# A change to a kernel

A Trainium2 kernel in raw Bass. Each change is traced through the code before it is run; then its result is given, and at the end why.

## The inputs

From the reference program:

~~~python
D_MODEL = 1024
BATCH = 1
SEQ = 1024
DEPTH = 1
D_MIX = D_MODEL
D_CONV = D_MIX // 2
CONV_GROUPS = 8
CONV_WIDTH = 31
D_HGRN = D_MIX - D_CONV
HGRN_HEADS = 4
HGRN_HEAD_DIM = D_HGRN // HGRN_HEADS
HGRN_CHUNK = 64
D_IN = 2 * D_CONV + 4 * D_HGRN
PEER_HEADS = 8
PEER_KEY_DIM = 256
PEER_N_KEYS = 128
PEER_N_EXPERTS = PEER_N_KEYS * PEER_N_KEYS
PEER_TOPK = 16
PEER_BLOCK = 128
EPS = 1e-6
kernel_name = "hybrid_conv_hgrn2_peer_block"
_drawn_inputs = setup_inputs
def setup_inputs(seed: int = 0) -> dict:
    key = jax.random.key(seed)
    ks = jax.random.split(key, 16)
    f32 = jnp.float32
    nrm = lambda k, shp, sc: jax.random.normal(k, shp, f32) * sc
    return {
        "x": jax.random.normal(ks[0], (BATCH, SEQ, D_MODEL), f32),
        "norm_mix_g": 1.0 + nrm(ks[1], (DEPTH, D_MODEL), 0.02),
        "w_in": nrm(ks[2], (DEPTH, D_MODEL, D_IN), D_MODEL ** -0.5),
        "conv_w": nrm(ks[3], (DEPTH, CONV_WIDTH, D_CONV), CONV_WIDTH ** -0.5),
        "conv_b": nrm(ks[4], (DEPTH, D_CONV), 0.02),
        "conv_norm_g": 1.0 + nrm(ks[5], (DEPTH, D_CONV), 0.02),
        "conv_norm_b": nrm(ks[6], (DEPTH, D_CONV), 0.02),
        "hgrn_lb_logits": nrm(ks[7], (DEPTH + 1, D_HGRN), 0.1),
        "hgrn_norm_g": 1.0 + nrm(ks[8], (DEPTH, D_HGRN), 0.02),
        "w_out": nrm(ks[9], (DEPTH, D_MIX, D_MODEL), D_MIX ** -0.5),
        "norm_ffn_g": 1.0 + nrm(ks[10], (DEPTH, D_MODEL), 0.02),
        "peer_w_query": nrm(ks[11], (DEPTH, D_MODEL, PEER_HEADS * PEER_KEY_DIM), D_MODEL ** -0.5),
        "peer_sub_keys": nrm(ks[12], (DEPTH, PEER_HEADS, 2, PEER_N_KEYS, PEER_KEY_DIM // 2),
                             (PEER_KEY_DIM // 2) ** -0.5),
        "peer_u": nrm(ks[13], (DEPTH, PEER_N_EXPERTS, D_MODEL), D_MODEL ** -0.5),
        "peer_v": nrm(ks[14], (DEPTH, PEER_N_EXPERTS, D_MODEL), 0.5),
        "final_norm_g": 1.0 + nrm(ks[15], (D_MODEL,), 0.02),
    }
def setup_inputs(seed=0):
    import zlib
    import numpy as np
    out = dict(_drawn_inputs(seed))
    spreads = {}
    factors = {}
    for name, (base, spread) in spreads.items():
        noise = np.random.default_rng([zlib.crc32(name.encode()), seed]).standard_normal(out[name].shape)
        drawn = base * np.exp(spread * noise) if base else spread * noise
        out[name] = __import__('jax').numpy.asarray(drawn.astype(out[name].dtype))
    for name, factor in factors.items():
        out[name] = (out[name] * factor).astype(out[name].dtype)
    return out
~~~

## The kernel

This version passes the check below. Parts that the changes do not touch are left out, as marked.

~~~python
from contextlib import ExitStack
import concourse.bass as bass
from concourse import mybir
from concourse.bass import IndirectOffsetOnAxis, ds
P = 128
T = 1024
D = 1024
TB = T // P
KC = D // P
HALF = 512
NH = T // HALF
CG = 4
TAPS = 31
PAD = TAPS - 1
# ... lines 15 to 18 left out
HP = 2 * HEADS
NK = 128
TOPK = 16
SEL = HEADS * TOPK
GATHERED = 2
# ... lines 24 to 30 left out
NSTAT = 16
# ... lines 32 to 57 left out
class Ring:
# ... lines 59 to 65 left out
    def high(self, act, s, turn):
        act.wait_ge(self.w_in[s], 16 * turn + 16)
        act.activation(self.wh[:, s, :], self.wf[:, s, :], ACT.Copy, scale=WS)
        act.activation(self.wf[:, s, :], self.wf[:, s, :], ACT.Copy, scale=WS).then_inc(self.w_hi, 1)
    def low(self, pool, s, item):
        pool.wait_ge(self.w_hi, item + (self.base + 1))
        pool.tensor_tensor(self.wl[:, s, :], self.wf[:, s, :], self.wh[:, s, :], ALU.subtract).then_inc(self.w_lo, 1)
# ... lines 73 to 88 left out
class NormSplit:
    def __init__(self, done, turn, src, scaled, small, psum, banks, ident, gain, xh, xl):
        self.first = TB * turn
        self.src, self.scaled, self.psum, self.banks = src, scaled, psum, banks
        self.ident, self.gain, self.xh, self.xl = ident, gain, xh, xl
        self.ss, self.ms, self.rms, self.rstd = (small[:, TB * i:TB * (i + 1)] for i in range(4))
# ... lines 95 to 97 left out
    def signals(sems):
        return [sems(f"norm_{n}") for n in ("sq", "ms", "rms", "rstd", "scaled", "tp", "hi", "lo")]
    def out(self, t, u):
        return slice(4 * u, 4 * u + 4), slice(t * P, (t + 1) * P)
# ... lines 102 to 111 left out
    def high(self, act, t):
        for u in range(2):
            k, cols = self.out(t, u)
            act.wait_ge(self.tp_done, 2 * (self.first + t) + u + 1)
            act.activation(self.xh[:, k, cols], self.bank(t, u).rearrange("p (k n) -> p k n", k=4),
                           ACT.Copy).then_inc(self.hi_ok, 1)
# ... lines 118 to 121 left out
    def scale(self, dve, t):
        dve.wait_ge(self.rms_done, self.first + t + 1)
        dve.reciprocal(self.rstd[:, t:t + 1], self.rms[:, t:t + 1]).then_inc(self.rstd_done, 1)
        dve.wait_ge(self.rstd_done, self.first + t + 1)
        dve.scalar_tensor_tensor(out=self.scaled[:, t % 3, :], in0=self.src[:, t, :], scalar=self.rstd[:, t:t + 1],
                                 in1=self.gain, op0=ALU.mult, op1=ALU.mult).then_inc(self.scaled_done, 1)
    def low(self, dve, t):
        for u in range(2):
            k, cols = self.out(t, u)
            dve.wait_ge(self.hi_ok, 2 * (self.first + t) + u + 1)
            dve.tensor_tensor(self.xl[:, k, cols], self.bank(t, u).rearrange("p (k n) -> p k n", k=4),
                              self.xh[:, k, cols], ALU.subtract).then_inc(self.lo_ok, 1)
# ... lines 134 to 145 left out
def hybrid_block(nc, x, const_f, const_b, const_m, const_e, params, mix_g, ffn_g, w_stream, w_v, w_out, w_q,
                 keys, u_t, u_rows, v_t, final_g, out, gates, acts, normed):
    top = ExitStack()
    with top:
        def sb(ctx, name, shape, dt):
            return ctx.enter_context(nc.sbuf_tensor(name, shape, dt))
        def sems(name):
            return top.enter_context(nc.semaphore(name))
        psum = top.enter_context(nc.psum_tensor("psum", [P, 8, HALF], F32))
# ... lines 155 to 164 left out
        region_y = sb(top, "region_y", [P, 8, T], F32)
        region_x = sb(top, "region_x", [P, 8, T], F32)
        def param(name):
            return par[:, PAR[name][0]:PAR[name][1]]
        const_in = sems("const_in")
        with nc.Block() as blk:
            @blk.sync
            def _(sp):
                sp.dma_start(cf[:, :], const_f).then_inc(const_in, 16)
                sp.dma_start(par[:, :], params).then_inc(const_in, 16)
                sp.wait_ge(const_in, 32)
# ... lines 176 to 179 left out
        with ExitStack() as outer:
            region_k = sb(outer, "region_k", [P, 8, T], F32)
            region_w = sb(outer, "region_w", [P, 8, T], F32)
            with ExitStack() as ctx:
                shared = mixer(nc, ctx, sb, sems, norms, psum, x, x_in, gain_in, mix_g, small, region_x, region_y, region_k, region_w, ident, group_mean,
                               stat, const_b, const_m, param, lbs, ring_in, w_stream, w_v, w_out, acts)
                project_out(nc, ctx, sb, sems, norms, psum, region_x, region_y, region_k, region_w, shared, param, const_e,
                            acts, ident, stat, x, x_in, gain_in, const_in, ffn_g, small, normed, ring_q, q_mm, w_q)
        h_acc = region_x
        xh, xl = halves(region_y)
        rows = sb(top, "rows", [P, GATHERED, 2 * SEL], I32)
# ... lines 191 to 193 left out
        share = sb(top, "share", [P, 3 * T], F32)
# ... lines 195 to 197 left out
        with ExitStack() as ctx:
            select_and_activate(nc, ctx, sb, sems, psum, scores, ident, iota16, const_b, xh, xl, ring_u, u_t,
                                gates, acts, rows, row_gate, dot, normed, u_rows, head)
        with ExitStack() as ctx:
            combine(nc, ctx, sb, sems, psum, h_acc, region_y, buffers, u_rows, v_t, normed, rows, row_gate,
                    dot, small, final_g, out, head)
class Head:
# ... lines 205 to 207 left out
        at = flat.shape[1] - 4 * size
        self.vh = flat[:, 0:at].bitcast(BF16).rearrange("p (s c n) -> p s c n", s=2, c=CPG)
        self.gt = flat[:, at:at + 2 * size].rearrange("p (s b c t) -> p s b c t", s=2, c=CPG, t=GT)
        self.at = flat[:, at + 2 * size:at + 4 * size].rearrange("p (s c n) -> p s c n", s=2, c=CPG)
# ... lines 212 to 227 left out
    def high_weight(self, act, c):
        act.wait_ge(self.w_ok, c + 1)
        act.activation(self.w_first[0][:, c, :], self.at[:, 0, c, :], ACT.Copy).then_inc(self.w_hi, 1)
    def low_weight(self, pool, c):
        pool.wait_ge(self.w_hi, c + 1)
        pool.tensor_tensor(self.w_first[1][:, c, :], self.at[:, 0, c, :], self.w_first[0][:, c, :],
                           ALU.subtract).then_inc(self.w_lo, 1)
# ... lines 235 to 240 left out
    def load_piece(self, sp, g, i):
        n = TD // GT // PIECES
        b = slice(i * n, (i + 1) * n)
# ... lines 244 to 249 left out
def mixer(nc, ctx, sb, sems, norms, psum, x, x_in, gain_in, mix_g, small, region_x, y, region_k, region_w, ident, group_mean, stat, const_b, const_m,
# ... lines 251 to 258 left out
    glu = sb(ctx, "glu", [P, CG, PAD + T], F32)
    gte = sb(ctx, "gte", [P, CG, T], F32)
    restart = sb(ctx, "restart", [P, T], BF16)
# ... lines 262 to 294 left out
    in_glu = glu[:, :, :].rearrange("p c n -> p (c n)")[:, 0:8 * CG * P].rearrange(
# ... lines 296 to 308 left out
    def gate_half(n):
        c, h = divmod(n, NH)
        return G[0] + c // 2, c % 2, c, slice(h * HALF, (h + 1) * HALF)
    def unit(buf, n):
        c, h = divmod(n, NH)
        return buf[:, c, h * HALF:(h + 1) * HALF]
# ... lines 315 to 325 left out
    with nc.Block() as blk:
        @blk.sync
        def _(sp):
# ... lines 329 to 348 left out
            def put(j):
                sp.wait_ge(wo_lo, j + 1)
                sp.dma_start(stash[j, :, 0:HALF], wo_h[:, j % 2, :].bitcast(F32)).then_inc(wo_out[j % 2], 16)
                sp.dma_start(stash[KC + j, :, 0:HALF], wo_l[:, j % 2, :].bitcast(F32)).then_inc(wo_out[j % 2], 16)
# ... lines 353 to 368 left out
        def _(pe):
            begin(pe, proj)
            def first_turn(s, h, start, end):
                b, cols = 2 * s + h, slice(h * HALF, (h + 1) * HALF)
# ... lines 373 to 376 left out
                for k in range(start, end):
                    row = slice(k * P, (k + 1) * P)
# ... lines 379 to 383 left out
            def turns(first, end, before_v, skip=0):
                with pe.Fori(first, end) as turn:
                    for s in range(2):
                        pe.wait_ge(w_lo, BASE + item(turn, s, before_v) + 1)
                        for h in range(NH):
                            b = 2 * s + h
                            cols = slice(h * HALF, (h + 1) * HALF)
                            pe.wait_ge(proj_out[b], BASE + skip + turn)
                            for k in range(KC):
                                row = slice(k * P, (k + 1) * P)
# ... lines 394 to 413 left out
            for t in range(TB):
                a, cols = psum[:, t % 4, :], slice(t * P, (t + 1) * P)
# ... lines 416 to 427 left out
            def gate_part(n, first, end):
# ... lines 429 to 433 left out
                for k in range(first, end):
                    row = slice(k * P, (k + 1) * P)
# ... lines 436 to 441 left out
            for n in range(TB):
# ... lines 443 to 467 left out
                for c in range(2):
                    r = slice(c * CHUNK, (c + 1) * CHUNK)
# ... lines 470 to 490 left out
        def _(act):
# ... lines 492 to 503 left out
            def forget(ps, c, h):
                act.activation(logf[:, ds(c, 1), h * HALF:(h + 1) * HALF], ps, ACT.Sigmoid, scale=BACK)
                return act.activation(key[:, ds(c, 1), h * HALF:(h + 1) * HALF], ps, ACT.Sigmoid, scale=-BACK)
            def gate(ps, c, h):
                return act.activation(glu[:, ds(c, 1), PAD + h * HALF:PAD + (h + 1) * HALF], ps, ACT.Sigmoid,
                                      scale=BACK)
            def silu_to(buf):
                return lambda ps, c, h: act.activation(buf[:, ds(c, 1), h * HALF:(h + 1) * HALF], ps, ACT.Silu,
# ... lines 512 to 528 left out
            for j in range(V_ITEMS):
                act.wait_ge(w_in[j % 2], 16 * (BEFORE_V + j // 2) + 16)
                act.activation(wvh[:, 2 * j:2 * j + 2, :], wf[:, j % 2, :].rearrange("p (a n) -> p a n", a=2),
                               ACT.Copy, scale=WS)
                act.activation(wf[:, j % 2, :], wf[:, j % 2, :], ACT.Copy, scale=WS).then_inc(w_hi, 1)
# ... lines 534 to 536 left out
            for t in range(TB):
                act.wait_ge(proj[t % 4], BASE + F[1] + t // 4 + 1)
                act.activation(val[:, t, :], psum[:, t % 4, :], ACT.Copy, scale=BACK).then_inc(proj_out[t % 4], 1)
# ... lines 540 to 542 left out
                act.activation(wo_h[:, t % 2, :], wo_raw[:, t % 2, :], ACT.Copy, scale=WS)
                act.activation(wo_raw[:, t % 2, :], wo_raw[:, t % 2, :], ACT.Copy, scale=WS).then_inc(wo_hi, 1)
# ... lines 545 to 553 left out
            def outputs(n):
                act.wait_ge(o_mm, BASE + 2 * n + 2)
                act.activation(y[:, 4:8, ds(n * P, P)], bank(5), ACT.Copy)
                act.activation(logf[:, :, ds(n * P, P)], bank(5), ACT.Square).then_inc(o_ok, 1)
            def centered(n):
                act.wait_ge(c_mm, n + 1)
                act.activation(unit(y, n), psum[:, C_BANK, :], ACT.Copy)
                act.wait_ge(k_mul, BASE + n * (LV + 2) + 1)
                act.activation(key[:, :, ds(n * P, P)], bank(C_BANK), ACT.Square).then_inc(c_ok, 1)
            def gates(n):
                _, _, c, cols = gate_half(n)
                act.wait_ge(g_mm, n + 1)
                act.activation(gte[:, c, cols], psum[:, G_BANK, :], ACT.Copy, scale=BACK).then_inc(g_out, 1)
            def decays(n, first):
# ... lines 568 to 585 left out
                act.activation(k_end_t, bank(2), ACT.Copy).then_inc(kt_ok, 1)
# ... lines 587 to 597 left out
        def _(pool):
# ... lines 599 to 601 left out
            pool.memset(glu[:, :, 0:PAD], 0.0).then_inc(pad_ok, 1)
            pool.dma_start(restart[:, :], const_b[:, P * 8:P * 8 + T]).then_inc(restart_in, 16)
# ... lines 604 to 608 left out
            for j in range(V_ITEMS):
                pool.wait_ge(w_hi, BASE + V_FIRST + j + 1)
                pool.tensor_tensor(wvl[:, 2 * j:2 * j + 2, :], wf[:, j % 2, :].rearrange("p (a n) -> p a n", a=2),
                                   wvh[:, 2 * j:2 * j + 2, :], ALU.subtract).then_inc(w_lo, 1)
# ... lines 613 to 615 left out
            for j in range(KC):
                pool.wait_ge(wo_hi, j + 1)
                pool.tensor_tensor(wo_l[:, j % 2, :], wo_raw[:, j % 2, :], wo_h[:, j % 2, :],
                                   ALU.subtract).then_inc(wo_lo, 1)
# ... lines 620 to 657 left out
        def _(dve):
            begin(dve, [lb_step, conv])
            dve.tensor_tensor(group_mean, ident, group_mean, ALU.subtract)
# ... lines 661 to 663 left out
            dve.tensor_tensor(tmp[1], l0, tmp[0], ALU.subtract).then_inc(lb_step, 1)
            dve.tensor_tensor(tmp[4], l1, tmp[0], ALU.subtract).then_inc(lb_step, 1)
# ... lines 666 to 681 left out
            def gated(pair, s):
                turn = AS[pair]
                for h in range(NH):
# ... lines 685 to 687 left out
                    a = glu[:, 2 * pair + s, PAD + h * HALF:PAD + (h + 1) * HALF]
# ... lines 689 to 693 left out
            def taps(pair, start, end):
                first = pair * 2 * TAPS
                with dve.Fori(start, end) as tap:
                    for i in range(2):
                        c = 2 * pair + i
                        dve.wait_ge(conv, BASE + 2 * tap + (first + i - 1))
                        dve.scalar_tensor_tensor(out=total(c), in0=glu[:, c, ds(tap, T)],
# ... lines 701 to 705 left out
            for pair in range(CG // 2):
# ... lines 707 to 709 left out
                for i in range(2):
# ... lines 711 to 713 left out
                    dve.tensor_scalar(total(c), glu[:, c, 0:T], cw[:, c * TAPS:c * TAPS + 1], cbias[:, c:c + 1],
# ... lines 715 to 723 left out
                for i in range(2):
                    c = 2 * pair + i
                    dve.wait_ge(conv, BASE + first + 2 * PAD + i - 1)
                    dve.scalar_tensor_tensor(out=y[:, c, :], in0=glu[:, c, PAD:PAD + T],
                                             scalar=cw[:, c * TAPS + PAD:c * TAPS + PAD + 1], in1=total(c),
                                             op0=ALU.mult, op1=ALU.add).then_inc(conv, 1)
            dve.wait_ge(restart_in, 16)
            for c in range(CG):
                dve.wait_ge(ln_ok, BASE + c + 1)
                dve.tensor_tensor_scan(logf[:, c, :], restart[:, :], logf[:, c, :], 0.0, ALU.mult,
                                       ALU.add).then_inc(conv, 1)
            begin(dve, [init, x_sub, q_mul, sc_ok, s_ok])
            def exponents(n):
                b_blk = logf[:, :, ds(n * P, P)]
                if not (isinstance(n, int) and n == 0):
                    dve.wait_ge(sc_mm, BASE + n * (LV + 1))
                for l in range(LV):
                    hs = CHUNK >> (l + 1)
                    bs = seg(b_blk, 2 * hs)
                    ref = bs[:, :, :, hs - 1:hs].to_broadcast([P, CG, P // (2 * hs), 2 * hs])
                    dve.tensor_tensor(seg(lev[l], 2 * hs), bs, ref, ALU.subtract).then_inc(x_sub, 1)
                if not (isinstance(n, int) and n == 0):
                    dve.wait_ge(kt_mm, BASE + n)
                bs = seg(b_blk, CHUNK)
                dve.tensor_tensor(seg(k_end, CHUNK), bs,
                                  bs[:, :, :, CHUNK - 1:CHUNK].to_broadcast([P, CG, P // CHUNK, CHUNK]),
                                  ALU.subtract).then_inc(x_sub, 1)
            def intra(n):
                q_blk = qry[:, :, ds(n * P, P)]
                for l in range(LV):
                    hs = CHUNK >> (l + 1)
                    dve.wait_ge(x_exp, BASE + n * (LV + 3) + (l + 1))
                    a = seg(lev[l], 2 * hs)[:, :, :, hs:2 * hs]
                    dve.tensor_tensor(a, a, seg(q_blk, 2 * hs)[:, :, :, hs:2 * hs], ALU.mult).then_inc(q_mul, 1)
                dve.wait_ge(x_exp, BASE + n * (LV + 3) + (LV + 2))
                dve.tensor_tensor(q_beg, q_beg, q_blk, ALU.mult).then_inc(q_mul, 1)
                dve.wait_ge(o_mm, BASE + 2 * n)
                for l in range(LV + 1):
                    dve.wait_ge(sc_mm, BASE + n * (LV + 1) + (l + 1))
                    dve.wait_ge(sc_ok, BASE + n * (LV + 1) + l)
                    dve.memset(decay[:, 0:1, 2:3], 0.0)
                    mask = cm[:, l * P:(l + 1) * P].rearrange("p (a t) -> p a t", a=1).to_broadcast([P, CG, P])
                    dve.copy_predicated(att, mask, bank(SCORE[l % NS])).then_inc(sc_ok, 1)
            def states(n):
                for c in range(2):
                    dve.wait_ge(u_mm, BASE + 2 * n + (c + 1))
                    dve.wait_ge(s_ok, BASE + 2 * n + c)
                    if c == 0:
                        dve.wait_ge(x_exp, BASE + n * (LV + 3) + (LV + 3))
                    else:
                        dve.wait_ge(o_mm, BASE + 2 * n + 1)
                    for hh in range(CG):
                        last = dve.scalar_tensor_tensor(out=state[1 - c][:, hh, :], in0=state[c][:, hh, :],
                                                        scalar=decay[:, hh, c:c + 1], in1=bank(3 + c)[:, hh, :],
                                                        op0=ALU.mult, op1=ALU.add)
                    last.then_inc(s_ok, 1)
            dve.wait_ge(conv, BASE + CG * TAPS + CG)
            exponents(0)
            dve.wait_ge(wo_lo, KC)
            for i in range(2):
                dve.wait_ge(wo_out[i], 32 * (KC // 2))
            dve.memset(att, 0.0)
            dve.memset(state[0], 0.0).then_inc(init, 1)
            dve.wait_ge(init, BASE + 1)
            dve.wait_ge(masks_in, 16)
            for b in range(4):
                dve.wait_ge(proj_out[b], BASE + G[0] + V_TURNS)
            with dve.Fori(0, TB - 1) as n:
                intra(n)
                exponents(n + 1)
                states(n)
            intra(TB - 1)
            states(TB - 1)
    return glu, gte, hg_flat, spare, hgrn_gain, wo_in
def project_out(nc, ctx, sb, sems, norms, psum, region_x, y, region_k, region_w, shared, param, const_e, stash, ident, stat,
                x, x_in, gain_in, const_in, ffn_g, small, normed, ring, q_mm, w_q):
    glu, gte, hg_flat, spare, hgrn_gain, wo_in = shared
    h_acc = region_x
    xh, xl = halves(y)
    yh, yl = halves(region_k)
    oh, ol = halves(region_w)
    sq_hgrn, sq_conv = region_k[:, 0:CG, :], region_k[:, CG:2 * CG, :]
    scaled = hg_flat[:, :].rearrange("p (s n) -> p s n", s=3)
# ... lines 807 to 812 stand in the diff
         "mm", "h_ok", "normed_out"))
    n = NormSplit(norms, 1, h_acc, scaled, small, psum, (0, 1, 2, 3), ident, gain, xh, xl)
    ORDER = [*range(CG, 2 * CG), *range(CG)]
    UNITS = [(c, h) for h in range(NH) for c in ORDER]
    PER_HALF = len(ORDER)
    def at(buf, unit):
        c, h = unit
        return buf[:, c, h * HALF:(h + 1) * HALF]
    def squares(c, h):
        if c >= CG:
            return at(sq_hgrn, (c - CG, h))
        u = NH * c + h
        return sq_conv[:, :, u * P:(u + 1) * P]
    def place(i):
        return sum(c >= CG for c, _ in UNITS[:i]), sum(c < CG for c, _ in UNITS[:i])
# ... lines 828 to 834 stand in the diff
                    sp.dma_start(part[:, k, :].bitcast(F32), stash[first + k.start:first + k.stop, :, 0:HALF].rearrange(
                        "j p n -> p j n")).then_inc(wo_in[i], 16)
            for i in range(TB // 2):
                load_pair(sp, h_acc, x, x_in, i)
                if i == 0:
                    sp.dma_start(gain, ffn_g).then_inc(gain_in, 16)
            ring.first_load(sp, w_q)
            for t in range(GATHERED):
                sp.wait_ge(n.scaled_done, n.first + t + 1)
                sp.dma_start(normed[t, :, :], scaled[:, t, :]).then_inc(normed_out, 16)
            sp.wait_ge(normed_out, 16 * GATHERED)
        @blk.tensor
        def _(pe):
            def stats(h, start, end):
                for c in range(start, end):
                    last = pe.matmul(psum[0:NSTAT, 6 + h, :], stat[:, c * NSTAT:(c + 1) * NSTAT], squares(c, h),
                                     start=(c == 0), stop=(c == 2 * CG - 1))
                if end == 2 * CG:
                    last.then_inc(stat_mm, 1)
            def spreads(start, end):
                for i in range(start, end):
                    c, h = UNITS[i]
# ... lines 857 to 864 stand in the diff
                if start == 0:
                    begin(pe, [q_mm], FOUR)
                    pe.wait_ge(ring.w_lo, FOUR + 1)
                    pe.wait_ge(n.lo_ok, 2 * (n.first + TB // 2))
                    pe.wait_ge(h_ok, 2 * TB - 3)
                a = psum[:, EARLY_BANK, :]
                for k in range(start, end):
                    row = slice(k * P, (k + 1) * P)
                    pe.matmul(a, ring.wh[:, 0, row], xh[:, k, 0:HALF], start=(k == 0), stop=False)
                    pe.matmul(a, ring.wh[:, 0, row], xl[:, k, 0:HALF], start=False, stop=False)
# ... lines 875 to 881 stand in the diff
            for i in range(2):
                pe.wait_ge(wo_in[i], 16 * (KC // 2) + 16 * 2)
            for t in range(TB):
                half = t // (TB // NH)
                rows = slice(t * P, (t + 1) * P)
                pe.wait_ge(low_dve, (half + 1) * CG)
                pe.wait_ge(low_pool, (half + 1) * CG)
                for h in range(2):
                    i = 2 * t + h
                    cols = slice(h * HALF, (h + 1) * HALF)
                    a = psum[:, 4 + i % 4, :]
                    if i == 2:
                        pe.wait_ge(root_ok, NH)
                    if i >= 4:
                        pe.wait_ge(h_ok, i - 3)
                    for k in range(KC):
                        pe.matmul(a, yh[:, k, rows], oh[:, k, cols], start=(k == 0), stop=False)
                        pe.matmul(a, yh[:, k, rows], ol[:, k, cols], start=False, stop=False)
                        last = pe.matmul(a, yl[:, k, rows], oh[:, k, cols], start=False, stop=(k == KC - 1))
                    last.then_inc(o_mm, 1)
                    if t == 0:
                        spreads(PER_HALF + 4 * h, PER_HALF + 4 * h + 4)
                if t == 1:
                    pe.wait_ge(scaled_ok, len(UNITS))
                if t >= 1:
                    n.transpose(pe, t - 1)
            first_query(0, KC // 2)
            n.transpose(pe, TB - 1)
            first_query(KC // 2, KC)
        @blk.scalar
        def _(act):
            g, b = param("conv_g"), param("conv_nb")
            def high(i):
                c, h = UNITS[i]
                hgrn, conv_units = place(i)
                if c >= CG:
                    act.wait_ge(gated_ok, hgrn + 1)
                else:
                    act.wait_ge(silu_ok, conv_units + 1)
                act.activation(at(yh, (c, h)), at(y, (c, h)), ACT.Copy,
                               scale=1.0 if c >= CG else XS).then_inc(hi_ok, 1)
            def shape(i):
                c, h = UNITS[i]
                if c < CG:
                    act.wait_ge(scaled_ok, i + 1)
                    act.activation(at(y, (c, h)), at(y, (c, h)), ACT.Silu, scale=g[:, c:c + 1],
                                   bias=b[:, c:c + 1]).then_inc(silu_ok, 1)
            for h in range(NH):
                act.wait_ge(stat_mm, h + 1)
                act.activation(rstd[:, h * HALF:(h + 1) * HALF], psum[0:NSTAT, 6 + h, :], ACT.Sqrt,
                               bias=EPS).then_inc(root_ok, 1)
                first = h * PER_HALF
# ... lines 934 to 939 stand in the diff
                        high(i - 1)
                high(first + PER_HALF - 1)
            ring.first_high(act)
            for t in range(TB):
                act.wait_ge(h_ok, 2 * t + 2)
                if t == 3:
                    act.wait_ge(normed_out, 16 * GATHERED)
                n.square(act, t)
                n.root(act, t)
                if t == 1:
                    act.wait_ge(low_dve, NH * CG)
                    act.wait_ge(low_pool, NH * CG)
                if t >= 1:
                    n.high(act, t - 1)
            n.high(act, TB - 1)
        @blk.vector
        def _(dve):
            def gate(i):
                c, h = UNITS[i]
                if c >= CG:
                    dve.wait_ge(scaled_ok, i + 1)
                    dve.wait_ge(gate_ok, h * CG + c - CG + 1)
                    dve.scalar_tensor_tensor(out=at(y, (c, h)), in0=at(y, (c, h)),
                                             scalar=hgrn_gain[:, c - CG:c - CG + 1], in1=at(gte, (c - CG, h)),
                                             op0=ALU.mult, op1=ALU.mult).then_inc(gated_ok, 1)
            def low(i):
                if UNITS[i][0] < CG:
                    dve.wait_ge(hi_ok, i + 1)
# ... lines 968 to 977 stand in the diff
                    dve.tensor_tensor(at(y, UNITS[i]), at(y, UNITS[i]), psum[:, i % 4, :],
                                      ALU.mult).then_inc(scaled_ok, 1)
                    if i > first:
                        gate(i - 1)
                    if i >= first + 3:
                        low(i - 3)
                for i in range(end - 3, end):
                    low(i)
            for t in range(TB):
                dve.wait_ge(x_in[t // 2], 32)
                for h in range(2):
                    i = 2 * t + h
                    dve.wait_ge(o_mm, i + 1)
                    a = h_acc[:, t, h * HALF:(h + 1) * HALF]
                    dve.scalar_tensor_tensor(out=a, in0=psum[:, 4 + i % 4, :], scalar=BACK, in1=a, op0=ALU.mult,
                                             op1=ALU.add).then_inc(h_ok, 1)
                n.mean(dve, t)
                if t == 0:
                    dve.wait_ge(gain_in, 32)
                n.scale(dve, t)
                if t >= 1:
                    n.low(dve, t - 1)
            n.low(dve, TB - 1)
        @blk.gpsimd
        def _(pool):
            for i, unit in enumerate(UNITS):
                if unit[0] >= CG:
                    pool.wait_ge(hi_ok, i + 1)
                    pool.tensor_tensor(at(yl, unit), at(y, unit), at(yh, unit), ALU.subtract).then_inc(low_pool, 1)
            ring.first_low(pool)
def queries(nc, ctx, sb, sems, psum, xh, xl, ring, q_mm, w_q, next_ring, u_t, keys, scores):
    wh, wl, w_lo = ring.wh, ring.wl, ring.w_lo
    qh = sb(ctx, "q_high", [P, 2, T], F16)
    ql = sb(ctx, "q_low", [P, 2, T], F16)
    kt = sb(ctx, "kt", [P, HP, NK], F32)
    kh = sb(ctx, "k_high", [P, HP, NK], F16)
    kl = sb(ctx, "k_low", [P, HP, NK], F16)
    q_hi, k_hi, k_lo = sems("qu_q_hi"), sems("qu_k_hi"), sems("qu_k_lo")
    k_in = sems("keys_in")
    q_ok, s_mm, s_ok = (sems(f"qu_{n}") for n in ("q_ok", "s_mm", "s_ok"))
    PAIRS = HP // 2
    def is_first(pair, b):
        return isinstance(pair, int) and pair == 0 and b == 0
    def q_bank(pair, b):
        return EARLY_BANK if is_first(pair, b) else b
    with nc.Block() as blk:
        @blk.sync
        def _(sp):
            sp.dma_start(kt[:, :, :], keys).then_inc(k_in, 16)
            with sp.Fori(1, PAIRS) as pair:
                for s in range(2):
                    sp.wait_ge(w_lo, FOUR + 2 * pair + s - 1)
                    ring.load(sp, s, w_q[ds(pair * 2 + s, 1), :, :])
            sp.wait_ge(w_lo, FOUR + HP)
            next_ring.first_load(sp, u_t)
        @blk.tensor
        def _(pe):
            begin(pe, [s_mm], FOUR)
            def body(pair):
                for s in range(2):
                    pe.wait_ge(w_lo, FOUR + 2 * pair + s + 1)
                    for h in range(NH):
                        b = 2 * s + h
                        if is_first(pair, b):
                            continue
                        cols = slice(h * HALF, (h + 1) * HALF)
                        pe.wait_ge(q_ok, FOUR + 4 * pair + (b - 3))
                        for k in range(KC):
                            row = slice(k * P, (k + 1) * P)
                            pe.matmul(psum[:, b, :], wh[:, s, row], xh[:, k, cols], start=(k == 0), stop=False)
                            pe.matmul(psum[:, b, :], wh[:, s, row], xl[:, k, cols], start=False, stop=False)
                            last = pe.matmul(psum[:, b, :], wl[:, s, row], xh[:, k, cols], start=False,
                                             stop=(k == KC - 1))
                        last.then_inc(q_mm, 1)
                for s in range(2):
                    for h in range(NH):
                        b = 2 * s + h
                        pe.wait_ge(q_ok, FOUR + 4 * pair + (b + 1))
                        pe.wait_ge(s_ok, FOUR + 4 * pair + (b - 3))
                        pe.wait_ge(k_lo, 1)
                        keys_h, keys_l = (k[:, ds(2 * pair + s, 1), :].rearrange("p a n -> p (a n)")
                                          for k in (kh, kl))
                        for j in range(4):
                            tokens = slice(h * HALF + j * P, h * HALF + (j + 1) * P)
                            a = psum[:, 4 + b, j * P:(j + 1) * P]
                            pe.matmul(a, qh[:, s, tokens], keys_h, start=True, stop=False)
                            pe.matmul(a, qh[:, s, tokens], keys_l, start=False, stop=False)
                            last = pe.matmul(a, ql[:, s, tokens], keys_h, start=False, stop=True)
                        last.then_inc(s_mm, 1)
            body(0)
            with pe.Fori(1, PAIRS) as pair:
                body(pair)
        @blk.scalar
        def _(act):
            begin(act, [q_hi], FOUR)
            def body(pair, next_high):
                for s in range(2):
                    for h in range(NH):
                        b = 2 * s + h
                        act.wait_ge(q_mm, FOUR + 4 * pair + (b + 1))
                        act.wait_ge(s_mm, FOUR + 4 * pair + (b - 3))
                        act.activation(qh[:, s, h * HALF:(h + 1) * HALF], psum[:, q_bank(pair, b), :], ACT.Copy,
                                       scale=1.0 / WS).then_inc(q_hi, 1)
                        if isinstance(pair, int) and pair == 0 and b == 0:
                            act.wait_ge(k_in, 16)
                            act.activation(kh[:, :, :], kt[:, :, :], ACT.Copy, scale=WS).then_inc(k_hi, 1)
# ... lines 1084 to 1095 left out
        def _(dve):
            begin(dve, [q_ok, s_ok], FOUR)
            def low(pair, s, h):
                b = 2 * s + h
                cols = slice(h * HALF, (h + 1) * HALF)
                dve.wait_ge(q_hi, FOUR + 4 * pair + (b + 1))
                dve.scalar_tensor_tensor(out=ql[:, s, cols], in0=psum[:, q_bank(pair, b), :], scalar=1.0 / WS,
                                         in1=qh[:, s, cols], op0=ALU.mult, op1=ALU.subtract).then_inc(q_ok, 1)
            def body(pair):
                for s in range(2):
                    for h in range(NH):
                        low(pair, s, h)
                        if isinstance(pair, int) and pair == 0 and s == h == 0:
                            dve.wait_ge(k_hi, 1)
                            dve.scalar_tensor_tensor(out=kl[:, :, :], in0=kt[:, :, :], scalar=WS, in1=kh[:, :, :],
                                                     op0=ALU.mult, op1=ALU.subtract).then_inc(k_lo, 1)
# ... lines 1112 to 1125 left out
def select_and_activate(nc, ctx, sb, sems, psum, scores, ident, iota16, const_b, xh, xl, ring, u_t, gates, acts, rows,
# ... lines 1127 to 1129 left out
    OCT = 8
    LANES = 2
    QUAD = OCT // 2
    ROWS = OCT // LANES
# ... lines 1134 to 1173 left out
    rest = work[:, 0:HP * NK].rearrange("p (h n) -> p h n", h=HP)
# ... lines 1175 to 1181 left out
    picks, parts = (head.share[:, i * T:(i + 1) * T].bitcast(BF16).rearrange("p (a t) -> p a t", a=2)
                    for i in range(2))
    gate = head.share[:, 2 * T:3 * T]
    flat = scores[:, :, :, :].rearrange("p a h n -> p (a h n)")
    at = 4 * D
# ... lines 1187 to 1190 left out
    hot = flat[:, at:at + 4 * P * OCT].bitcast(BF16).rearrange("p (r n q i t) -> p r n q i t", r=2, n=4, q=ROWS, i=P)
    iota_x = parts[:, 0, :].rearrange("p (i t) -> p i t", t=OCT)
# ... lines 1193 to 1202 left out
    def slots(eng, pick, lead, spread, between=None, unroll=None, few=None, last=None):
# ... lines 1204 to 1214 left out
        for j in range(LOOP):
            spread(FIRST_G + j, j % 2, 0, j)
        with eng.Fori(1, SPREAD // LOOP if last is None else SWITCH - 1) as n:
            for j in range(LOOP):
                spread(LOOP * n + (FIRST_G + j), j % 2, n, j)
        if last is not None:
            n = SWITCH - 1
            for j in range(LOOP):
                (spread if j < LOOP - 2 else last)(LOOP * n + (FIRST_G + j), j % 2, n, j)
# ... lines 1224 to 1243 left out
    with nc.Block() as blk:
        @blk.sync
        def _(sp):
# ... lines 1247 to 1254 left out
            def spread(s, par, n, j):
# ... lines 1256 to 1272 left out
            slots(sp, pick, lambda s, par, j: pick(s, par, None, j), spread, unroll=alone)
# ... lines 1274 to 1276 left out
        def _(pe):
            def unit(s, par, h):
                after(pe, a_ge, 2 * s + (h - 3))
                cols = slice(GATHERED * P + h * DHALF, GATHERED * P + (h + 1) * DHALF)
                a = psum[:, 2 * par + h, 0:DHALF]
                for n in range(KC):
                    row = slice(n * P, (n + 1) * P)
# ... lines 1284 to 1313 left out
            def spread(s, par, n, j):
# ... lines 1315 to 1323 left out
            slots(pe, pick, lead, spread)
        @blk.scalar
        def _(act):
# ... lines 1327 to 1332 left out
            def pick(s, par, n, j, slot=None):
                if n is not None and j == 0:
                    after(act, step, STEPS * n - STEPS + CAND_DONE)
                    act.activation(sc[:, :, :], scores[:, ds(n, 1), :, :].rearrange("p a h n -> p (a h) n"),
                                   ACT.Copy).then_inc(sc_in, 1)
# ... lines 1338 to 1350 left out
            def keep_selection(n):
# ... lines 1352 to 1354 left out
                act.activation(picks[:, :, ds(n * P - P, P)],
                               psum[:, 7, 0:2 * P].rearrange("p (a t) -> p a t", a=2), ACT.Copy).then_inc(tp_ok, 1)
                act.activation(gate[:, ds(n * P - P, P)], psum[:, 7, 2 * P:3 * P], ACT.Copy).then_inc(tp_ok, 1)
            def spread(s, par, n, j):
                half = half_spread(n, j)
                for h in range(2):
# ... lines 1361 to 1366 left out
                    for b in range(2):
                        at = OCT * (o % 4) + 4 * b
                        act.activation(tile[:, u, :, at:at + 4].rearrange("p c t -> p t c"),
                                       psum[:, 4 + 2 * r + b, :].rearrange("p (t c) -> p t c", t=4),
                                       ACT.Copy).then_inc(g_ok, 1)
# ... lines 1372 to 1377 left out
            slots(act, pick, lead, spread)
        @blk.gpsimd
        def _(pool):
# ... lines 1381 to 1400 left out
            def gather(group, index, slot, tile, used):
# ... lines 1402 to 1404 left out
                pool.tensor_copy(step_rows[:, index, :],
                                 rows[:, tile, ds(SLOT_ROWS * group - SEL * tile, SLOT_ROWS)]).then_inc(step_ok, 1)
# ... lines 1407 to 1414 left out
            def spread(s, par, n, j, tile=0):
                gather_next(LOOP * n + (j + LEAD + 2), (j + 2) % RING, tile)
                ring.low(pool, par, s + 2)
            def last(s, par, n, j):
                spread(s, par, n, j, 1)
# ... lines 1420 to 1431 left out
            slots(pool, pick, lead, spread, load_iota, few=few, last=last)
        @blk.vector
        def _(dve):
# ... lines 1435 to 1455 left out
            def search(n, groups):
# ... lines 1457 to 1476 left out
                by_head(HP, [
                    lambda h: dve.max(best[:, h, 0:8], sc[:, h, :]),
                    lambda h: (dve.match_replace(rest[:, h, :], best[:, h, 0:8], sc[:, h, :], NEG),
                               dve.max_index(bidx[:, h, 0:8], best[:, h, 0:8], sc[:, h, :]))[1],
                    lambda h: dve.max(best[:, h, 8:16], rest[:, h, :]),
                    lambda h: dve.max_index(bidx[:, h, 8:16], best[:, h, 8:16], rest[:, h, :])])
# ... lines 1483 to 1504 left out
                then(dve.tensor_tensor(ex[:, :, :], tops[:, :, :],
                                       tops[:, :, 0:1].to_broadcast([P, HEADS, TOPK]), ALU.subtract))
# ... lines 1507 to 1512 left out
                then(dve.tensor_tensor(rank[:, :, 1, :], part[2], rank[:, :, 1, :], ALU.subtract))
# ... lines 1514 to 1532 left out
            def octet(n, o):
                r = o % 2
                def per_token(ap):
                    return ap.rearrange("p (q a t) -> p q a t", q=ROWS, a=1).to_broadcast([P, ROWS, P, LANES])
                iota = iota_2[:, :, :, :].to_broadcast([P, ROWS, P, LANES])
# ... lines 1538 to 1542 left out
                dve.tensor_tensor(hot[:, r, 2], hot[:, r, 1], per_token(parts[:, 0, tokens]), ALU.mult)
                dve.tensor_tensor(hot[:, r, 3], hot[:, r, 1], per_token(parts[:, 1, tokens]),
                                  ALU.mult).then_inc(hot_ok, 1)
            def keep(n):
# ... lines 1547 to 1552 left out
                dve.tensor_copy(rows[:, n, :], rowf[:, :, :].rearrange("p i k -> p (i k)")).then_inc(pre, 1)
# ... lines 1554 to 1568 left out
            dve.tensor_copy(parts[:, 0, :], gate).then_inc(pre, 1)
            dve.wait_ge(pre, 2 * GATHERED + 2)
            dve.tensor_tensor(parts[:, 1, :], gate, parts[:, 0, :], ALU.subtract).then_inc(pre, 1)
# ... lines 1572 to 1591 left out
def combine(nc, ctx, sb, sems, psum, h_acc, region_y, buffers, u_rows, v_t, normed, rows, row_gate, dot,
# ... lines 1593 to 1596 left out
    vh, gt, at = head.vh, head.gt, head.at
# ... lines 1598 to 1607 left out
    PLAN_V = [("one", 0), ("one", 1), ("first", 0), ("one", 2), ("one", 3), ("first", 1), ("one", 4), ("one", 5),
              ("first", 2), ("one", 6), ("one", 7)]
# ... lines 1610 to 1631 left out
    ss, rms, rstd = (small[:, TB * i:TB * (i + 1)] for i in range(3))
# ... lines 1633 to 1660 left out
    with nc.Block() as blk:
# ... lines 1662 to 1682 left out
        def _(pe):
            def body(g, par, half, of_u):
                pe.wait_ge(v_lo, CPG * g + CPG)
                pe.wait_ge(w_lo, CPG * g + CPG)
                for o in range(O):
                    rows, cols = slice((o // 2) * P, (o // 2 + 1) * P), slice((o % 2) * HALF, (o % 2 + 1) * HALF)
# ... lines 1689 to 1691 left out
                    for c in range(CPG):
                        pe.matmul(a, wh[par][:, c, rows], vh[:, par, c, cols], start=(c == 0), stop=False)
                        pe.matmul(a, wh[par][:, c, rows], vl[:, par, c, cols], start=False, stop=False)
                        last = pe.matmul(a, wl[par][:, c, rows], vh[:, par, c, cols], start=False,
# ... lines 1696 to 1699 left out
        def _(act):
            def body(g, par, half, of_u):
                after(act, y_mm, O * g - O)
                for what, c in split_order(g):
# ... lines 1704 to 1706 left out
                    if what == "v":
                        act.wait_ge(v_in[c], 16 * g + 16)
                        act.activation(vh[:, par, c, :], vf[c], ACT.Copy).then_inc(v_hi, 1)
                    else:
                        act.wait_ge(w_ok, CPG * g + (c + 1))
                        act.activation(wh[par][:, c, :], at[:, par, c, :], ACT.Copy).then_inc(w_hi, 1)
# ... lines 1713 to 1725 left out
        def _(pool):
            def body(g, par, half, of_u):
                def low_v(c):
                    pool.wait_ge(v_hi, CPG * g + (c + 1))
                    pool.tensor_tensor(vl[:, par, c, :], vf[c], vh[:, par, c, :],
                                       ALU.subtract).then_inc(v_lo, 1)
                def low_w(c):
                    pool.wait_ge(w_hi, CPG * g + (c + 1))
                    pool.tensor_tensor(wl[par][:, c, :], at[:, par, c, :], wh[par][:, c, :],
                                       ALU.subtract).then_inc(w_lo, 1)
                def indices():
# ... lines 1737 to 1740 left out
                    if of_u:
                        pool.tensor_copy(step_rows[:, par, 0:U_ONE], rows[:, 1, ds(U_ONE * g + U_DONE, U_ONE)])
                        last = pool.tensor_copy(step_rows[:, par, U_ONE:N_U],
                                                rows[:, 0, ds(V_FIRST * g + SEL, V_FIRST)])
                    else:
                        pool.tensor_copy(step_rows[:, par, 0:V_ONE],
                                         rows[:, 1, ds(V_ONE * g + (SEL - V_ONE * PHASE), V_ONE)])
                        last = pool.tensor_copy(
                            step_rows[:, par, V_ONE:N_V],
                            rows[:, 0, ds(V_LAST * g + (SEL + (V_FIRST - V_LAST) * PHASE), V_LAST)])
# ... lines 1751 to 1789 left out
        def _(dve):
            def take(g, j, of_u):
# ... lines 1792 to 1800 left out
                else:
                    if kind == "one":
# ... lines 1803 to 1809 left out
            def finish(i):
                t = TILES[i]
                dve.wait_ge(rms_ok, i + 1)
                dve.reciprocal(rstd[:, t:t + 1], rms[:, t:t + 1]).then_inc(rs_ok, 1)
                dve.wait_ge(rs_ok, i + 1)
                dve.scalar_tensor_tensor(out=h_acc[:, t, :], in0=total(t), scalar=rstd[:, t:t + 1],
# ... lines 1816 to 1862 left out
def _layout(i):
# ... lines 1864 to 1868 left out
    belongs = np.zeros((NSTAT, 2 * CG, P), f)
# ... lines 1870 to 1873 left out
    size = np.full((NSTAT, 1, 1), GROUP, f)
    size[2 * CG:] = P
    stat = (belongs / size).transpose(2, 1, 0).reshape(P, 2 * CG * NSTAT)
    iota16 = np.broadcast_to(np.arange(TOPK, dtype=f), (P, TOPK))
    restart = np.ones((P, T), f)
# ... lines 1879 to 1886 left out
    cols = lambda v, n: np.asarray(v, f).reshape(n, P).T
    w_in = np.asarray(i["w_in"])[0].reshape(KC, P, 6, CG, P)
    stream = w_in[:, :, [1, 0, 3, 2, 5]].transpose(2, 3, 1, 0, 4).reshape(5 * CG, P, D)
    w_v = w_in[:, :, 4].reshape(KC // 2, 2, P, HALF).transpose(0, 2, 1, 3).reshape(KC // 2, P, D)
    conv_w = np.asarray(i["conv_w"])[0].T.reshape(CG, P, TAPS).transpose(1, 0, 2).reshape(P, CG * TAPS)
# ... lines 1892 to 1895 left out
    return {
        "x": c(np.asarray(i["x"]).reshape(T, D)),
# ... lines 1898 to 1900 left out
        "const_e": c(belongs.reshape(NSTAT, 2 * CG * P)),
# ... lines 1902 to 1914 left out
def kernel(**inputs):
# ... lines 1916 to 1922 left out
    args.append(nc.dram_tensor("out_0_dram", (T, D), F32, kind="ExternalOutput").ap())
# ... lines 1924 to 1928 left out
    return np.asarray(r.results[0]["out_0_dram"]).reshape(1, T, D)
~~~

## The check

Each version is built for the chip and then run in the instruction-level simulator with its race detector on. The run must end, and the outputs must be finite and agree with the reference within bounds. A version can fail by a data race, a semaphore race, a deadlock, NaN or inf, wrong values, a read of memory that it has not written, or a refusal by the build. The simulator fills memory that was never written with NaN and refuses most reads of bytes that still belong to an earlier tile.

## Change 1, to the kernel above

~~~diff
--- before.py
+++ after.py
@@ -807,6 +807,13 @@
     gain = spare[:, :]
     spread = glu[0:NSTAT, 0, 0:2 * CG * P].rearrange("p (c n) -> p c n", n=P)
     rstd = glu[0:NSTAT, 1, 0:T]
+    PARTS = [slice(32 * i, 32 * i + NSTAT) for i in range(3)]
+    ROWS = PARTS[-1].stop
+    spread_16 = glu[0:ROWS, 2, 0:CG * P].bitcast(BF16).rearrange("p (c n) -> p c n", n=P)
+    parts = glu[0:ROWS, 3, 0:HALF // 2].bitcast(BF16)
+    rest = glu[0:NSTAT, 3, HALF // 2:HALF // 2 + HALF]
+    middle = glu[0:NSTAT, 2, CG * P:CG * P + HALF // 2].bitcast(BF16)
+    part_ok, cleared = sems("po_part"), sems("po_cleared")
     (stat_mm, root_ok, rstd_ok, spread_mm, scaled_ok, gated_ok, gate_ok, silu_ok, hi_ok, low_dve, low_pool, o_mm,
      h_ok, normed_out) = (sems(f"po_{n}") for n in (
          "stat_mm", "root", "rstd", "spread_mm", "scaled", "gated", "gate", "silu", "hi", "low_dve", "low_pool",
@@ -828,7 +835,8 @@
     with nc.Block() as blk:
         @blk.sync
         def _(sp):
-            sp.dma_start(glu[0:NSTAT, 0, 0:2 * CG * P], const_e).then_inc(const_in, 16)
+            for rows in PARTS:
+                sp.dma_start(glu[rows, 0, 0:2 * CG * P], const_e).then_inc(const_in, 16)
             for half in range(2):
                 k = slice(half * KC // 2, (half + 1) * KC // 2)
                 for i, (part, first) in enumerate(((oh, 0), (ol, KC))):
@@ -857,8 +865,14 @@
                     pe.wait_ge(rstd_ok, h + 1)
                     if i >= 4:
                         pe.wait_ge(scaled_ok, i - 3)
-                    pe.matmul(psum[:, i % 4, :], spread[:, c, :], rstd[:, h * HALF:(h + 1) * HALF], start=True,
-                              stop=True).then_inc(spread_mm, 1)
+                    if h == 0:
+                        pe.matmul(psum[:, i % 4, :], spread[:, c, :], rstd[:, 0:HALF], start=True,
+                                  stop=True).then_inc(spread_mm, 1)
+                    else:
+                        pe.wait_ge(cleared, 2)
+                        pe.wait_ge(part_ok, 5)
+                        pe.matmul(psum[:, i % 4, :], spread_16[:, c, :], parts, start=True,
+                                  stop=True).then_inc(spread_mm, 1)
             stats(0, 0, 2 * CG)
             stats(1, 0, CG + 1)
             def first_query(start, end):
@@ -875,7 +889,7 @@
                     last = pe.matmul(a, ring.wl[:, 0, row], xh[:, k, 0:HALF], start=False, stop=(k == KC - 1))
                 if end == KC:
                     last.then_inc(q_mm, 1)
-            pe.wait_ge(const_in, 48)
+            pe.wait_ge(const_in, 80)
             spreads(0, 4)
             stats(1, CG + 1, 2 * CG)
             spreads(4, PER_HALF)
@@ -934,6 +948,13 @@
                 for c in range(CG):
                     act.activation(at(gte, (c, h)), at(gte, (c, h)), ACT.Silu).then_inc(gate_ok, 1)
                 act.wait_ge(stat_mm, NH)
+                if h == 1:
+                    one = rstd[:, HALF:T]
+                    act.wait_ge(rstd_ok, 2)
+                    act.wait_ge(cleared, 2)
+                    act.activation(parts[PARTS[0], :], one, ACT.Copy).then_inc(part_ok, 1)
+                    act.wait_ge(part_ok, 2)
+                    act.activation(parts[PARTS[1], :], rest, ACT.Copy).then_inc(part_ok, 1)
                 for i in range(first, first + PER_HALF):
                     shape(i)
                     if i > first:
@@ -968,10 +989,24 @@
                     dve.scalar_tensor_tensor(out=at(yl, UNITS[i]), in0=at(y, UNITS[i]), scalar=XS,
                                              in1=at(yh, UNITS[i]), op0=ALU.mult, op1=ALU.subtract).then_inc(
                                                  low_dve, 1)
+            dve.memset(glu[0:ROWS, 2, 0:CG * P], 0.0)
+            dve.memset(glu[0:ROWS, 3, 0:HALF // 2], 0.0).then_inc(cleared, 1)
+            dve.wait_ge(cleared, 1)
+            dve.wait_ge(const_in, 80)
+            for rows in PARTS:
+                last = dve.tensor_copy(glu[rows, 2, 0:CG * P].bitcast(BF16), glu[rows, 0, 0:2 * CG * P])
+            last.then_inc(cleared, 1)
             for h in range(NH):
                 dve.wait_ge(root_ok, h + 1)
                 a = rstd[:, h * HALF:(h + 1) * HALF]
                 dve.reciprocal(a, a).then_inc(rstd_ok, 1)
+                if h == 1:
+                    dve.wait_ge(part_ok, 1)
+                    dve.tensor_tensor(rest, a, parts[PARTS[0], :], ALU.subtract).then_inc(part_ok, 1)
+                    dve.wait_ge(part_ok, 2)
+                    dve.tensor_copy(middle, rest).then_inc(part_ok, 1)
+                    dve.wait_ge(part_ok, 4)
+                    dve.tensor_tensor(parts[PARTS[2], :], rest, middle, ALU.subtract).then_inc(part_ok, 1)
                 first, end = h * PER_HALF, (h + 1) * PER_HALF
                 for i in range(first, end):
                     dve.wait_ge(spread_mm, i + 1)
~~~

### Trace

1. The hunks in order.
 - Names: `PARTS` (rows 0:16, 32:48, 64:80), `ROWS` = 80, views `spread_16`, `parts`, `rest` and `middle` in `glu`, semaphores `part_ok` and `cleared`.
 - sync: one load of `const_e` becomes three, each adding 16 to `const_in`.
 - tensor, `spreads`: for h == 1 the fp32 matmul becomes a bf16 one over 80 rows, after waits on `cleared` and `part_ok`.
 - tensor: the `const_in` wait goes from 48 to 80.
 - scalar, h == 1: two copies into `parts`.
 - vector: two memsets and three copies before the loop; for h == 1 two subtractions and one copy.

2. Bytes of the views. A `glu` plane has PAD + T = 30 + 1024 = 1054 floats per partition.
 - `spread_16` takes plane 2, floats 0 to 511, giving 1024 bf16 elements, or 8 blocks of 128.
 - `middle` takes plane 2, floats 512 to 767, giving 512 bf16.
 - `parts` takes plane 3, floats 0 to 255, giving 512 bf16; `rest` takes floats 256 to 767.
 - `const_e` fills plane 0, floats 0 to 1023; `rstd` is plane 1.
 Nothing overlaps, and all views stay within 1054 floats. No SBUF is added. Each float slice starts on a 4-byte boundary, so its bf16 view is aligned.

3. Does anything else still use these `glu` bytes? The mixer's uses are in its own `nc.Block()`, which ends before this block. In this block the printed uses are `spread` and `rstd`, in planes 0 and 1. `gte`, `hg_flat` and `spare` are separate names. No printed access collides.

4. `const_in` count. The first block adds two times 16 and waits for 32. Three loads add 48, so all are complete at 80. The old value, 32 + 16 = 48, agrees with the old wait. Both the PE and DVE wait for the full sum, so the order in which the three land does not matter. Each load has a 16 by 1024 source and destination.

5. First DVE instructions. `dve.memset(glu[0:ROWS, 2, 0:CG * P], 0.0)` and the memset of plane 3 precede `then_inc(cleared, 1)` on the second. The Trainium skill's tensor page calls VectorE's queue strict FIFO; the second memset's completion therefore stands behind the first. `dve.wait_ge(cleared, 1)` then separates these writes from the three `tensor_copy` writes. The copies convert rows 0:16, 32:48 and 64:80 to bf16, and the last one raises `cleared` to 2. They need only memsets and DMAs, so this early stretch cannot block on another engine.

6. Are the gap rows finite? The matmul contracts 80 rows, of which 16:32 and 48:64 receive no data. The memsets start at partition 0 and cover all 80 rows in both `spread_16` (floats 0:512) and `parts` (floats 0:256). These gaps hold zero times zero. The question of NaN from unwritten bytes ends with those two memsets.

7. `part_ok`, traced by value.
 - ACT: after `rstd_ok` 2 and `cleared` 2, writes `parts[0:16]`; value 1.
 - DVE: `wait_ge(part_ok, 1)`, writes `rest` = a − part 0; value 2.
 - ACT waits for 2 and copies `rest` to `parts[32:48]`; DVE waits for 2 and copies `rest` to `middle`. These two may finish in either order, giving 3 and then 4.
 - DVE waits for 4 and writes `parts[64:80]` = `rest` − `middle`; value 5.
 - PE waits for 5.
 Can a wait be met by the wrong increment? No wait asks for 3. Value 2 cannot contain either of the concurrent increments, because each comes after a wait for 2. Value 4 needs both, as the fifth increment comes after the wait for 4. Each value waited for therefore names one set of increments.

8. Data dependencies around it. DVE's `reciprocal` writes `a`, and the next DVE instruction reads `a`. The skill's vector page warns that the drain does not make such a read safe. Here the wait on `part_ok` 1 follows an ACT copy that itself waited on `rstd_ok` 2, so completion is covered transitively. `rest` is covered by value 2 and `middle` by 4. No later line writes `rstd`, `rest`, `middle` or `parts`. `cleared` 2 puts ACT's writes after the memset, and DVE's last write was later on its own queue and behind the same chain.

9. Deadlock trial. For h = 0, ACT finishes `high(7)`, letting DVE do `low(5)` to `low(7)`. ACT at h = 1 passes `stat_mm` 2, since the PE issues `stats(1, CG + 1, 2 * CG)` before `spreads(4, PER_HALF)`, and emits `root_ok` 2 ahead of its wait for `rstd_ok` 2. DVE then emits `rstd_ok` 2 and waits for ACT's first copy, which follows the four `gte` Silus. PE meets the new waits at i = 8, in t = 0 after the first eight k steps; i = 8 also waits for `scaled_ok` 5, done in the first half. The chain needs no unit of the second half, as `shape(8)` comes after ACT's copies and DVE's unit 8 comes after its fifth increment. At i = 15 the waits are already satisfied. No cycle appears.

10. Operand legality. Slices begin at partitions 0, 32 and 64. `tensor_tensor` into `parts[64:80]` has both SBUF inputs, `rest` and `middle`, in quadrant 0; the other subtraction also has both in quadrant 0. The skill's hang rule for two inputs in different quadrants is therefore not touched. Only outputs move to another quadrant, which its model counts as a held instruction rather than an error. The matmul has bf16 operands on 80 rows, 128 columns, N = 512, and fp32 output in one bank, `i % 4`, as before.

11. Values. Each bf16 part carries about 8 significant bits, so three carry about 24: high, copy of the remainder, and remainder of that. Three copies of the same `const_e` rows sum them. `belongs` starts from zeros and is divided by size only for `stat`; its fill lines are left out, but membership entries would convert to bf16 exactly. The parts' first rounding is ACT's Copy, and the subtraction reads the stored bf16 value, so the split is self-consistent. Stat rows without members get a finite reciprocal of sqrt(EPS) under zero weights.

12. Weighing. The riskiest new access is the PE read of `parts`, written by two engines through one semaphore; `pe.wait_ge(part_ok, 5)` together with DVE's `wait_ge(part_ok, 4)` closes it. The remaining doubt is the cross-quadrant output and the shared semaphore's treatment by the race detector. No fault was found, and a pass is forecast.

Verdict before the run: it passes the check (chance of passing: 87 in 100).

### Result

The version passed the check. It also gave the right result on a Trainium2 chip.

## Why change 1 passed

A near version failed with a data race:

~~~text
RaceCondition: Serialization hazard (Pool instruction with Q7 core 0 reading SBUF partitions 32-47 then Pool instruction with Q7 core 2 reading SBUF partitions 32-47): the earlier instruction is Pool instruction #121 and engine Pool is only synchronized with Pool instructions through #119 when the current instruction issues; two Q7 cores both reading, or both writing, the same 16 SBUF partitions at the same time can corrupt data and hang the Pool engine (seen on trn2 hardware). Make the Pool engine wait for the earlier instruction's completion before it issues the current one.
Earlier instruction:
[cut]
~~~

From that version to this one:

~~~diff
--- before.py
+++ after.py
@@ -990,4 +990,11 @@
                                              in1=at(yh, UNITS[i]), op0=ALU.mult, op1=ALU.subtract).then_inc(
                                                  low_dve, 1)
+            dve.memset(glu[0:ROWS, 2, 0:CG * P], 0.0)
+            dve.memset(glu[0:ROWS, 3, 0:HALF // 2], 0.0).then_inc(cleared, 1)
+            dve.wait_ge(cleared, 1)
+            dve.wait_ge(const_in, 80)
+            for rows in PARTS:
+                last = dve.tensor_copy(glu[rows, 2, 0:CG * P].bitcast(BF16), glu[rows, 0, 0:2 * CG * P])
+            last.then_inc(cleared, 1)
             for h in range(NH):
                 dve.wait_ge(root_ok, h + 1)
@@ -1029,11 +1036,4 @@
         @blk.gpsimd
         def _(pool):
-            pool.memset(glu[0:ROWS, 2, 0:CG * P], 0.0)
-            pool.memset(glu[0:ROWS, 3, 0:HALF // 2], 0.0).then_inc(cleared, 1)
-            pool.wait_ge(cleared, 1)
-            pool.wait_ge(const_in, 80)
-            for rows in PARTS:
-                last = pool.tensor_copy(glu[rows, 2, 0:CG * P].bitcast(BF16), glu[rows, 0, 0:2 * CG * P])
-            last.then_inc(cleared, 1)
             for i, unit in enumerate(UNITS):
                 if unit[0] >= CG:
~~~

The riskiest place is the preparation of `spread_16`: three back-to-back copies whose operands start at partitions 0, 32 and 64, with no wait between them. Here they are `dve.tensor_copy(glu[rows, 2, 0:CG * P].bitcast(BF16), glu[rows, 0, 0:2 * CG * P])`. Each reads and writes its own 16 rows, `dve.wait_ge(cleared, 1)` puts them behind the memsets, and `last.then_inc(cleared, 1)` stands on the last of them.

The near version issued the same lines on `pool`. The rule comes from the message: two Q7 cores that both read, or both write, the same 16 partitions at one time need a completion wait between their instructions. The cores count from the operand's start partition, so partitions 32-47 belong to core 0 of a copy starting at 32, but to core 2 of an instruction starting at 0. The message names a core-0 read of 32-47 followed by a core-2 read of them. That fits the copy of rows 32:48 and, likely, a later full-height `pool.tensor_tensor(at(yl, unit), ...)`; its `hi_ok` wait does not wait for Pool's own copies. The pair's second instruction is not printed.

Moving the block to VectorE leaves no such copies on Pool. PE's read of the split is ordered by `pe.wait_ge(part_ok, 5)`.

The trace in hindsight. The forecast was right. Steps 5 to 7 decided it: the DVE order, the cleared gap rows and the `part_ok` values 1, 2, 4 and 5 all recount. One sentence of step 10 is false as written: "Only outputs move to another quadrant" leaves out the three `dve.tensor_copy` lines, whose inputs `glu[rows, 0, 0:2 * CG * P]` also start at partitions 32 and 64. Each copy has a single SBUF input, so step 10's conclusion about the hang rule stands. The pass settles step 12's doubts about outputs in another quadrant and the shared semaphore as far as the check goes, and the separate chip run gave the right result. Step 11 rested on left-out lines for the fill of `belongs`, and step 3 on what is printed of the block. The trace never asked what the choice of VectorE spares, which is where the near version broke.

To carry over. When small copies at start partitions such as 32 or 64 are placed on the Pool queue beside full-height Pool instructions, check for a completion wait between them, because the Q7 cores count from each operand's start partition.
